# A change to a kernel

A Trainium2 kernel in raw Bass. Each change is traced through the code before it is run; then its result is given, and at the end why.

## The inputs

From the reference program:

~~~python
D_MODEL = 1024
BATCH = 1
SEQ = 256
DEPTH = 2
CTX_LEN = 256
GRID_W = 64
N_EVEN = (DEPTH + 1) // 2
N_ODD = DEPTH // 2
EPS = 1e-6
CONV_W = 3
SSD_HEADS = 8
SSD_HEAD_DIM = 64
SSD_INNER = SSD_HEADS * SSD_HEAD_DIM
SSD_GROUPS = 2
SSD_STATE = 64
SSD_CHUNK = 128
SSD_CONV_DIM = SSD_INNER + 2 * SSD_GROUPS * SSD_STATE
ATT_Q_HEADS = 8
ATT_KV_HEADS = 2
ATT_HEAD_DIM = 64
ATT_BLOCK = 128
WINDOW = 128
ROPE_THETA = 10000.0
ML_HEADS = 8
ML_QK_DIM = 64
ML_V_DIM = 128
ML_CHUNK = 128
ML_INNER = ML_HEADS * ML_V_DIM
ML_QKV = 2 * ML_HEADS * ML_QK_DIM + ML_INNER
N_EXPERTS = 16
N_GROUPS = 4
TOPK_GROUP = 1
TOP_K = 2
D_EXPERT = 512
EVEN_SIZES = (SSD_INNER, SSD_CONV_DIM, 2 * SSD_HEADS, ATT_Q_HEADS * ATT_HEAD_DIM, ATT_KV_HEADS * ATT_HEAD_DIM, ATT_KV_HEADS * ATT_HEAD_DIM)
EVEN_IN = sum(EVEN_SIZES)
EVEN_MIX = SSD_INNER + ATT_Q_HEADS * ATT_HEAD_DIM
ODD_SIZES = (ML_QKV, ML_INNER, 2 * ML_HEADS, 2 * ML_HEADS)
ODD_IN = sum(ODD_SIZES)
~~~

The reference program's inputs, by name, type and shape:

~~~text
x: float32 [1, 256, 1024]
c: float32 [1, 1024]
ctx: float32 [1, 256, 1024]
c_ctx: float32 [1024]
router_w: float32 [1024, 16]
router_b: float32 [16]
norm_mix: float32 [2, 1024]
norm_ffn: float32 [2, 1024]
w_mod: float32 [2, 1024, 6144]
b_mod: float32 [2, 6144]
ev_w_in: float32 [1, 1024, 2064]
ev_conv_w: float32 [1, 3, 768]
ev_conv_b: float32 [1, 768]
ev_dt_bias: float32 [1, 2, 8]
ev_a_log: float32 [1, 2, 8]
ev_d_skip: float32 [1, 8]
ev_ssd_norm: float32 [1, 512]
ev_q_norm: float32 [1, 64]
ev_k_norm: float32 [1, 64]
ev_sink: float32 [1, 8]
ev_w_out: float32 [1, 1024, 1024]
od_w_in: float32 [1, 1024, 3104]
od_conv_w: float32 [1, 3, 2048]
od_conv_b: float32 [1, 2048]
od_igate_b: float32 [1, 2, 8]
od_fgate_b: float32 [1, 2, 8]
od_head_norm: float32 [1, 1024]
od_w_out: float32 [1, 1024, 1024]
moe_w1: float32 [2, 16, 1024, 512]
moe_w3: float32 [2, 16, 1024, 512]
moe_w2: float32 [2, 16, 512, 1024]
~~~

## The kernel

This version passes the check below. Parts that the changes do not touch are left out, as marked.

~~~python
import concourse.bass as bass
from concourse import mybir
from concourse.alu_op_type import AluOpType as ALU
import numpy as np
F32 = mybir.dt.float32
BF16 = mybir.dt.bfloat16
U32 = mybir.dt.uint32
ACT = mybir.ActivationFunctionType
AX = mybir.AxisListType
P = 128
D = 1024
KD = D // P
NT = 4
TOK = NT * P
STREAM = 256
# ... lines 16 to 26 left out
DV = 128
VA = DV + 1
E = 16
FE = 512
KF = FE // P
RMAX = TOK // P
NCOL = RMAX * E
NSLOT = 4
MSLOT = 8
ARENA_SLOTS = range(2, 6)
# ... lines 37 to 41 left out
def hybrid_program(nc, x, c, ctx, c_ctx, router_w, router_b, norm_mix, norm_ffn, w_mod, b_mod,
# ... lines 43 to 47 left out
    def S(name):
        if name not in sems:
            sems[name] = nc.alloc_semaphore(name)
        return sems[name]
# ... lines 52 to 57 left out
    def sb(name, shape, dt=F32):
        return nc.alloc_sbuf_tensor(name, shape, dt)
    ring = sb("ring", [P, NSLOT, 4096])
    xres = sb("xres", [P, NT, D])
    cf = sb("cf", [P, const_f.shape[1]])
    cb = sb("cb", [P, const_b.shape[1]], BF16)
    colsa = sb("colsa", [P, 72])
    colsb = sb("colsb", [P, 64])
    spad = sb("spad", [P, KD, 32])
    bcol = sb("bcol", [P, 4, 2 * MODC])
# ... lines 68 to 74 stand in the diff
    ssdn = sb("ssdn", [P, SSD_IN])
    qkw = sb("qkw", [P, 10, 64])
    hnorm = sb("hnorm", [P, D])
    stat = sb("stat", [P, 64])
# ... lines 79 to 93 stand in the diff
    edesc = cf[:, 144:160]
    tokid = cf[:, 160:164]
# ... lines 96 to 107 stand in the diff
    arena = sb("arena", [P, AREA])
    def view(at, shape, dt=F32):
        n = int(np.prod(shape))
        assert at + n <= AREA, (at + n, AREA)
        v = arena[:, at:at + n]
        names = "abcd"[:len(shape)]
        if len(shape) == 1:
            return v
        return v.rearrange(f"p ({' '.join(names)}) -> p {' '.join(names)}", **dict(zip(names, shape)))
# ... lines 117 to 140 left out
    qT = view(4096, [4, TOK])
    kT2 = view(6144, [2, TOK])
    kdup = view(7168, [NT, 4, 64])
    ptb = [view(16384 + 2048 * i, [4, 2, 2, P]) for i in range(2)]
# ... lines 145 to 154 stand in the diff
    def cols(w, a, b):
        return w[:, a:b].rearrange("(k p) n -> p k n", p=P), (b - a) * KD
# ... lines 157 to 171 left out
    def slot(i, n, k=KD):
        return ring[:, i % NSLOT, 0:k * n].rearrange("p (k n) -> p k n", k=k)
# ... lines 174 to 180 stand in the diff
        if e == 0:
            return int(kind == "w3")
# ... lines 183 to 193 left out
    pe_more, act_more, dve_more, pool_more, sp_more = (counter() for _ in range(5))
    pe, act, dve, pool, sp = nc.tensor, nc.scalar, nc.vector, nc.gpsimd, nc.sync
    def dve_step(ins):
        ins.then_inc(S("dve_step"), 1)
        dve.wait_ge(*dve_more("dve_step"))
    def act_step(ins):
        ins.then_inc(S("act_step"), 1)
        act.wait_ge(*act_more("act_step"))
    def pool_step(ins):
        ins.then_inc(S("pool_step"), 1)
        pool.wait_ge(*pool_more("pool_step"))
# ... lines 205 to 213 left out
    PARAMS = [
# ... lines 215 to 219 left out
    ]
    PARAMS += [
# ... lines 222 to 228 stand in the diff
        (ssdn[:, :], ev_ssd_norm[0].partition_broadcast(P)),
        (qkw[:, 0, :], ev_q_norm[0].partition_broadcast(P)),
        (qkw[:, 8, :], ev_k_norm[0].partition_broadcast(P)),
        (hnorm[:, :], od_head_norm[0].partition_broadcast(P)),
# ... lines 233 to 238 left out
    PARAMS_IN = 16 * len(PARAMS)
    def act_setup():
        act.wait_ge(*act_more("cols_ready"))
        act.activation(stat2[:, 0, 0:16], colsa[:, 32:48], ACT.Exp, scale=-1.0).then_inc(S("c_exp"), 1)
    def act_setup_rest():
        act.wait_ge(S("params"), PARAMS_IN)
        act.activation(rowpar[:, 4:5], rowpar[:, 1:2], ACT.Exp).then_inc(S("c_exp"), 1)
    def pe_setup():
        pe.wait_ge(S("first_params"), 16 * len(FIRST_PARAMS))
        pe.transpose(psum[:, 0, 0:16], rc[0:16, :], ident[0:16, 0:16]).then_inc(S("cols_full"), 1)
    def pe_setup_rest():
        pe.wait_ge(S("params"), PARAMS_IN)
# ... lines 251 to 253 left out
        for b in range(4):
            mm = pe.transpose(psum[:, 5, P + 2 * MODC * b:P + 2 * MODC * (b + 1)], brow[0:2 * MODC, P * b:P * b + P],
                              ident[0:2 * MODC, 0:2 * MODC])
# ... lines 257 to 262 stand in the diff
        dve.wait_ge(*dve_more("cols_ready"))
        dve.wait_ge(*dve_more("c_exp"))
# ... lines 265 to 298 left out
    def act_mod(m):
        act.wait_ge(*act_more("mod_full"))
        if m > 0:
            act.wait_ge(*act_more("modcol_full"))
        act.activation(modrow[:], bank(7), ACT.Copy).then_inc(S("modrow_ready"), 1)
# ... lines 304 to 332 left out
    def act_rstd(n):
        v, y = stat2[:, 0, 0:n], stat2[:, 1, 0:n]
        act.wait_ge(*act_more("var_ready"))
# ... lines 336 to 359 left out
    def act_evac_ht(l, which, tiles, k):
        act.wait_ge(*act_more("ht_full", 1 if k == 0 else 2))
        for dst, src, a, b in ht_halves(l, which, tiles, k):
# ... lines 363 to 397 left out
    def pe_in_even():
        done, at = [], None
        for i, (kind, b, who) in enumerate(IN_EVEN):
# ... lines 401 to 403 left out
            bk = i % 6
            pos = EV0 + {"xbc": b // 4, "dt": 1, "kv": 2, "q": 3, "z": 4}[kind]
            if pos != at:
                weights_here(pos)
                at = pos
# ... lines 409 to 424 left out
        for i, (kind, b, who) in enumerate(IN_EVEN):
# ... lines 426 to 438 left out
    def act_conv():
        for b in range(6):
            act.wait_ge(*act_more("conv_ready"))
            act.activation(xbcT[:, b, :], xbcT[:, b, :], ACT.Silu).then_inc(S("conv_done"), 1)
    def dve_conv(dst, src, wcol, bcol):
        dst = dst.rearrange("p (s n) -> p s n", s=src.shape[1])
# ... lines 445 to 498 left out
    def act_log1p_exp(e):
        act.wait_ge(*act_more("row_dve"))
        act.activation(e, e, ACT.Exp, scale=-1.0).then_inc(S("row_act"), 1)
    def act_log1p_ln(w):
        act.wait_ge(*act_more("row_dve"))
        act.activation(w, w, ACT.Ln).then_inc(S("row_act"), 1)
    def rows(a, q):
# ... lines 506 to 533 left out
    def act_ssd_rows():
# ... lines 535 to 537 left out
        act.wait_ge(*act_more("row_dve"))
# ... lines 539 to 569 left out
    def act_ssd_prepare():
        act.wait_ge(S("qk_normed"), 1)
        for t in range(NT):
            act.wait_ge(*act_more("pre_full"))
            act.activation(xs[:, t, :], bank(t), ACT.Copy).then_inc(S("xs_ready"), 1)
        act.wait_ge(*act_more("pre_full", 6))
        act.activation(eb.rearrange("p s r -> p (s r)"), bank(3, 4 * ROWS), ACT.Copy).then_inc(S("xs_ready"), 1)
# ... lines 577 to 650 left out
    def act_ssd():
        for i in range(8):
            for g in range(2):
                act.wait_ge(*act_more("arg_ready"))
# ... lines 655 to 657 left out
    def dve_ssd():
        for i, (st, d) in enumerate(SSD_ITER):
# ... lines 660 to 665 left out
            if st < 3:
                dve.wait_ge(*dve_more("state_full"))
                for g in range(2):
                    a = slice(64 * g, 64 * g + 64)
                    v = sbd[d][a, 256 * g:256 * g + 256]
                    col = DIR1 * d + 4 * g
# ... lines 672 to 702 left out
    def act_ssd_out():
        for t in range(NT):
            act.wait_ge(*act_more("yz_ready"))
# ... lines 706 to 854 left out
    def act_grow(streams, rows):
        for s in streams:
            for half in range(2):
                act.wait_ge(*act_more("grow_full"))
                act.activation(rows[s][:, 512 * half:512 * half + 512], bank(6 + half), ACT.Copy).then_inc(S("grow_done"), 1)
# ... lines 860 to 923 left out
    def pe_in_odd():
# ... lines 925 to 928 left out
        def transposes(j):
            kind, b = IN_ODD[j]
            pe.wait_ge(S("conv_done"), 6 + j + 1)
            bk = 4 + j % 2
# ... lines 933 to 938 left out
        at = None
        for j, (kind, b) in enumerate(IN_ODD):
            bk = (j + 2) % 4
# ... lines 942 to 946 left out
            if pos != at:
                weights_here(pos)
                at = pos
# ... lines 950 to 971 left out
    def act_in_odd():
        act_log1p_exp(rows(sqo, 2))
        act.wait_ge(*act_more("raw_cleared"))
        act_more("in_full", EVEN_FILLS + 2)
        def silu(j):
            kind, b = IN_ODD[j]
            v = accv[:, j % 4, :] if kind == "v" else (qTo if kind == "q" else kTo)[:, b, :]
            act.wait_ge(*act_more("conv_ready"))
            act.activation(v, v, ACT.Silu).then_inc(S("conv_done"), 1)
        for j, (kind, b) in enumerate(IN_ODD):
# ... lines 982 to 985 left out
            act.wait_ge(*act_more("in_full"))
            if j >= 4:
                act.wait_ge(S("conv_ready"), 6 + j - 3)
            bk = (j + 2) % 4
            if kind == "q":
                act.activation(rawo[:, j % 4, 1, 1:STREAM + 1], bank(bk, STREAM), ACT.Copy).then_inc(S("raw_ready"), 1)
# ... lines 992 to 997 left out
        for n in range(4):
            act.wait_ge(*act_more("in_full"))
            act.activation(og[:, n % 2, 512 * (n // 2):512 * (n // 2) + 512], bank((18 + n) % 4), ACT.Tanh, scale=0.5
                           ).then_inc(S("og_done"), 1)
    def dve_in_odd():
# ... lines 1003 to 1014 left out
        def tok(j):
# ... lines 1016 to 1018 left out
            dst = ktok[:, :, P * b:P * b + P] if kind == "k" else vaug[:, :, b, 0:DV]
            dve.tensor_copy(dst, src).then_inc(S("tok_done"), 1)
        for j, (kind, b) in enumerate(IN_ODD):
# ... lines 1022 to 1043 left out
    def dve_od_rows():
# ... lines 1045 to 1072 left out
        for q in (b, w4, d5):
            last = dve.memset(q[:, 0:STREAM], 0.0)
            dve_step(last) if q is not d5 else last.then_inc(S("row_dve"), 1)
# ... lines 1076 to 1081 left out
    def act_od_rows():
        v, f, b, w4, d5 = (rows(sqo, q) for q in range(5))
        act.wait_ge(*act_more("row_dve"))
# ... lines 1085 to 1087 left out
        act.activation(w4, w4, ACT.Exp, scale=-1.0)
        act.activation(d5, d5, ACT.Exp)
        act.activation(SPA[:, 0:3], SPA[:, 0:3], ACT.Exp).then_inc(S("row_act"), 1)
    def pe_ml_prepare():
# ... lines 1092 to 1102 left out
        for n in range(4):
            t, odd = n // 2, n % 2
# ... lines 1105 to 1189 left out
    def dve_ml():
# ... lines 1191 to 1208 left out
        for i, (st, d) in enumerate(SSD_ITER):
            t = tile_of(st, d)
            if st >= 2:
# ... lines 1212 to 1230 left out
                dst = hacc[:, t - 2, :] if d == first_dir(t) else num
# ... lines 1232 to 1251 left out
    def act_ml():
        for i in range(4):
            for g in range(2):
                act.wait_ge(*act_more("arg_ready"))
# ... lines 1256 to 1275 left out
    def act_ml_out():
        for t in OUT_ORDER:
            act_rstd(H)
            for half in range(2):
                act.wait_ge(*act_more("cat_full"))
                act.activation(catT[:, 4 * half:4 * half + 4, P * (t + 2):P * (t + 3)], bank(2 * t + half).rearrange("p (b n) -> p b n", b=4),
                               ACT.Copy).then_inc(S("cat_act"), 1)
    def rtv(at, shape):
# ... lines 1284 to 1293 stand in the diff
        mm.then_inc(S("score4_full"), 1)
        pe.wait_ge(*pe_more("srow_ready"))
# ... lines 1296 to 1314 left out
        mm.then_inc(S("pos_full"), 1)
# ... lines 1316 to 1324 stand in the diff
        act.wait_ge(S("modcol_full"), 2 * MODC)
        act.activation(modrow[:, 0:n], bank(4, n), ACT.Copy).then_inc(S("srow_ready"), 1)
        act.wait_ge(*act_more("neg_ready"))
        v = rtv(0, [NT, E])[:, 0:len(tiles), :]
        act.activation(v, v, ACT.Exp, scale=-1.0).then_inc(S("sig_exp"), 1)
        for i, t in enumerate(tiles):
            act.wait_ge(*act_more("back_full"))
            act.activation(htok[:, t, :].rearrange("p (b n) -> p b n", b=2), psum[:, 2 * (i % 2):2 * (i % 2) + 2, :], ACT.Copy
# ... lines 1333 to 1345 stand in the diff
        mx, mn, c23 = (rtv(448 + 32 * j, [NT, 4, 2])[:, 0:n] for j in range(3))
# ... lines 1347 to 1353 stand in the diff
        dve.tensor_reduce(sc, bank(5, P * n).rearrange("p (t g r) -> p t r g", t=n, g=4)[:, :, 0:E, :], AX.X, ALU.add
# ... lines 1355 to 1382 left out
        dve.tensor_tensor(maskb[:, 0:n, :], oh1, oh2, ALU.add).then_inc(S("mask_ready"), 1)
# ... lines 1384 to 1391 stand in the diff
            dve_step(dve.tensor_tensor(t16, pos, oh, ALU.mult))
            dve_step(dve.tensor_reduce(p1[:, :, j:j + 1], t16, AX.X, ALU.add))
            dve.tensor_tensor(slot1[:, j, 0:n, :], bc(iotab.unsqueeze(1), n, P), bc(p1[:, :, j:j + 1], n, P), ALU.is_equal
                              ).then_inc(S("dve_step" if j == 0 else "slot1_ready"), 1)
            if j == 0:
# ... lines 1397 to 1406 stand in the diff
        dve_step(dve.scalar_tensor_tensor(p1, q1, -float(P), p1, ALU.mult, ALU.add))
# ... lines 1408 to 1415 stand in the diff
            dve_step(dve.tensor_reduce(one[:, :, j:j + 1], t16, AX.X, ALU.add))
        dve_step(dve.tensor_tensor(s1, one[:, :, 0:1], one[:, :, 1:2], ALU.add))
        dve_step(dve.reciprocal(s1, s1))
# ... lines 1419 to 1428 stand in the diff
        pool.wait_ge(S("hstored"), 16 * (NT * l + n))
    def pool_table(l, tiles):
# ... lines 1431 to 1444 stand in the diff
    def expert_weights(l, kind, e):
        w, landed, n = home(l, load_of(kind, e))
        pe.wait_ge(landed, n)
# ... lines 1448 to 1463 stand in the diff
    def either(eng, l, e, full, narrow):
        with eng.If(long_list(eng, l, e)):
            full(l, e)
# ... lines 1467 to 1496 stand in the diff
        w = expert_weights(l, "w2", e)
# ... lines 1498 to 1511 left out
    def pe_moe(l):
# ... lines 1513 to 1612 stand in the diff
            sp.wait_ge(*wait)
        sp.dma_start(dst, src).then_inc(S(f"w_ready{pos % NSLOT}"), 16)
# ... lines 1615 to 1618 left out
    EXPERT_USES = [(kind, sem) for kind, sem in (("w1", "h1_full"), ("w3", "h3_full"), ("w2", "y_full"))]
    def used_by_moe(l):
        at = {}
        for e in range(E):
            for kind, sem in EXPERT_USES:
                at[load_of(kind, e)] = (sem, E * l + e + 1)
# ... lines 1625 to 1641 left out
    def sp_before(l):
        if l == 0:
            for dst, src in FIRST_PARAMS:
                sp.dma_start(dst, src).then_inc(S("first_params"), 16)
        srcs, base = (before0, 0) if l == 0 else (before1, OD0)
        for i, (src, _) in enumerate(srcs):
            sp_load(base + i, src, free_wait(base + i))
            if l == 0 and i == 2:
                for dst, src in TOKENS:
                    sp.dma_start(dst, src).then_inc(S("tokens_in"), 16)
            if l == 0 and i == NSLOT - 1:
                sp.wait_ge(S("zeroed"), 1)
                for dst, src in PARAMS:
                    sp.dma_start(dst, src).then_inc(S("params"), 16)
    def sp_moe(l):
        order = sorted((load_of(kind, e), kind, e) for kind in ("w1", "w3", "w2") for e in range(E))
        for i, kind, e in order:
            src = expert_src(l, kind, e)
            dst, landed, _ = home(l, i)
            free = arena_free(l, i) if i % MSLOT in ARENA_SLOTS else free_wait(ring_pos(l, i))
            sp.wait_ge(*free)
            sp.dma_start(dst.rearrange("p (k n) -> p k n", k=src.shape[1]), src).then_inc(landed, 16)
    def extra_rounds(eng, l, tiles, body, ahead=None):
        eng.wait_ge(S("rows_ready"), l + 1)
        longest = eng.value_load(flag[0:1, l:l + 1], min_val=0, max_val=TOK)
# ... lines 1667 to 1673 left out
    def extra(l, name):
        return S(f"extra_{name}{l}")
    XPOS = [MOE_BASE[l] + IN_RING for l in range(2)]
    def sp_extra(l, tiles):
        def ahead():
            sp.wait_ge(S("y_full"), E * (l + 1))
        def body(r, e, n):
            sp.wait_ge(S("rows_ready"), l + 1)
            sp.wait_ge(extra(l, "turn"), n + 1)
            for i, kind in enumerate(("w1", "w3", "w2")):
                src = expert_src(l, kind, e)
                dst = ring[:, (XPOS[l] + i) % NSLOT, :].rearrange("p (k n) -> p k n", k=src.shape[1])
                sp.dma_start(dst, src).then_inc(extra(l, "w"), 16)
            sp.wait_ge(S("rows_ready"), l + 1)
            sp.wait_ge(extra(l, "y"), n + 1)
        extra_rounds(sp, l, tiles, body, ahead)
# ... lines 1690 to 1710 stand in the diff
            for j in range(2):
                w = slot(XPOS[l] + j, 512)
                for k in range(KD):
                    mm = pe.matmul(bank(j), xT[0][:, k, :], w[:, k, :], start=k == 0, stop=k == KD - 1)
# ... lines 1715 to 1721 stand in the diff
            for half in range(2):
                for k in range(KF):
                    mm = pe.matmul(bank(2 + half), aT[0][:, k, :], w[:, k, 512 * half:512 * half + 512], start=k == 0, stop=k == KF - 1)
            mm.then_inc(extra(l, "y"), 1)
        extra_rounds(pe, l, tiles, body, lambda: pe_drained(l))
# ... lines 1727 to 1746 stand in the diff
            dve.tensor_copy(yb[0][:, 0:512], bank(2))
            dve.tensor_copy(yb[0][:, 512:1024], bank(3)).then_inc(extra(l, "yout"), 1)
        extra_rounds(dve, l, tiles, body)
    def ybuf(j, i):
        return view(9216 + 1024 * (2 * i + j), [D])
# ... lines 1752 to 1781 stand in the diff
            last = i == len(tiles) - 1
# ... lines 1783 to 1792 left out
    with nc.Block() as block:
        @block.sync
        def _(eng):
# ... lines 1796 to 1801 left out
            for i, t in enumerate(LAT):
                sp.wait_ge(S("comb_done"), NT + i + 1)
                sp.dma_start(out[0, P * i:P * i + P, :], xres[:, t, :]).then_inc(S("stored"), 16)
            sp.wait_ge(S("stored"), 32)
# ... lines 1806 to 1824 left out
        def _(eng):
# ... lines 1826 to 1833 left out
            act.wait_ge(*act_more("raw_cleared"))
# ... lines 1835 to 1909 left out
        def _(eng):
# ... lines 1911 to 1939 left out
            pe_extra(1, LAT)
# ... lines 1941 to 1947 stand in the diff
    f[:, 160:164] = np.arange(P)[:, None] + P * np.arange(NT)
# ... lines 1949 to 1952 left out
    ang = np.concatenate([(pos // 64)[:, None] * inv, (pos // 64)[:, None] * inv,
                          (pos % 64)[:, None] * inv, (pos % 64)[:, None] * inv], axis=1).astype(np.float32)
    cos, sin = np.cos(ang), np.sin(ang)
    sin[:, 0:16] *= -1
# ... lines 1957 to 1966 stand in the diff
    b[:, 2 * P:3 * P] = i[:, None] < i[None, :]
    b[:, 384:896] = np.tile(np.where(i[:, None] > i[None, :], NEG, 0.0), (1, 4))
    b[:, 896:1408] = np.tile(np.where(i[:, None] < i[None, :], NEG, 0.0), (1, 4))
# ... lines 1970 to 1993 left out
~~~

## The check

Each version is built for the chip and then run in the instruction-level simulator with its race detector on. The run must end, and the outputs must be finite and agree with the reference within bounds. A version can fail by a data race, a semaphore race, a deadlock, NaN or inf, wrong values, a read of memory that it has not written, or a refusal by the build. The simulator fills memory that was never written with NaN and refuses most reads of bytes that still belong to an earlier tile.

## Change 1, to the kernel above

~~~diff
--- before.py
+++ after.py
@@ -68,7 +68,6 @@
     modrow = sb("modrow", [P, 512])
     mcol = sb("mcol", [P, 2, 48, 2])
     acol = sb("acol", [P, 2, 2, 2, KD])
-    rw = sb("rw", [P, KD, E])
     rbias = sb("rbias", [P, E])
     rowpar = sb("rowpar", [ROWS, 8])
     brd = sb("brd", [P, 8 + 8])
@@ -79,15 +78,16 @@
     stat2 = sb("stat2", [P, 3, 64])
     zrow = sb("zrow", [P, NCOL], U32)
     idx = sb("idx", [P, NCOL], U32)
-    idxg = sb("idxg", [P, 1], U32)
+    idxg = sb("idxg", [P, 2], U32)
+    idxl = sb("idxl", [P, 6, E], U32)
     flag = sb("flag", [1, 2], U32)
     cnts = sb("cnts", [1, 2 * (E + 1)], U32)
     rt = sb("rt", [P, 816])
     rw32 = sb("rw32", [P, KD, 32])
     tok32 = sb("tok32", [P, NT], U32)
+    pair32 = sb("pair32", [P, 2, NT], U32)
     maskb = sb("maskb", [P, NT, E], BF16)
     gatew = sb("gatew", [P, NT, 2])
-    rowy = sb("rowy", [P, NT, 2], U32)
     rowi = sb("rowi", [P, NT, 2], U32)
     ident = cf[:, 0:P]
     eiota = cf[:, 128:144]
@@ -96,12 +96,14 @@
     ones = cf[:, 164:164 + P]
     cosb = cf[:, 292:292 + 128].rearrange("p (t n) -> p t n", t=2)
     sinb = cf[:, 420:420 + 128].rearrange("p (t n) -> p t n", t=2)
+    listsum = cf[0:3 * E, 548:596].rearrange("p (l e) -> p l e", l=3)
+    listadd = cf[:, 596:602]
     identb = cb[:, 0:P]
     onesb = cb[:, P:2 * P]
     upper = cb[:, 2 * P:3 * P]
     decmask = [cb[:, 384 + 512 * d:384 + 512 * (d + 1)] for d in range(2)]
     iotab = cb[:, 2432:2432 + P]
-    tokparts = cb[:, 2560:2560 + 2 * NT].rearrange("p (t a) -> p t a", t=NT)
+    tokparts = cb[:, 2560:2560 + 6 * NT].rearrange("p (j t a) -> p j t a", j=2, t=NT)
     attmask = [cb[:, 1408 + 512 * i:1408 + 512 * (i + 1)] for i in range(2)]
     room = (nc.sbuf_bytes_remaining() if callable(nc.sbuf_bytes_remaining) else nc.sbuf_bytes_remaining) // 4
     AREA = room - 64
@@ -145,10 +147,10 @@
     pbuf = [view(20480 + 512 * i, [TOK]) for i in range(3)]
     att = view(23296, [4, NT * H])
     slot1 = view(8192, [512]).bitcast(BF16).rearrange("p (j t s) -> p j t s", j=2, t=NT)
-    tokat = view(8704, [128]).bitcast(BF16).rearrange("p (j t a e) -> p j t a e", j=2, t=NT, a=2)
+    tokat = view(8704, [192]).bitcast(BF16).rearrange("p (j t a e) -> p j t a e", j=2, t=NT, a=3)
     hdram = [nc.dram_tensor(f"hdram{l}", [n, D], F32, kind="Internal").ap() for l, n in enumerate((TOK, STREAM))]
-    ydram = [nc.dram_tensor(f"ydram{l}", [n * E, D], F32, kind="Internal").ap() for l, n in enumerate((TOK, STREAM))]
-    table = [nc.dram_tensor(f"table{l}", [NCOL * P, 1], U32, kind="Internal").ap() for l in range(2)]
+    ydram = [nc.dram_tensor(f"ydram{l}", [2 * n, D], F32, kind="Internal").ap() for l, n in enumerate((TOK, STREAM))]
+    table = [[nc.dram_tensor(f"table{l}{a}", [NCOL * P, 1], U32, kind="Internal").ap() for a in "xy"] for l in range(2)]
     psum = nc.alloc_psum_tensor("psum", [P, 8, 512], F32)
     def bank(b, n=512):
         return psum[:, b, 0:n]
@@ -174,7 +176,9 @@
     def expert_src(l, kind, e):
         w = {"w1": moe_w1, "w3": moe_w3, "w2": moe_w2}[kind][l]
         we = w[e] if isinstance(e, int) else w[bass.ds(e, 1)].rearrange("a d n -> (a d) n")
-        return we.rearrange("(k p) n -> p k n", p=P)
+        if kind == "w2":
+            return we.rearrange("(g p k) n -> p g (k n)", g=2, p=P)
+        return we.rearrange("(p k) n -> p k n", p=P)
     def load_of(kind, e):
         if kind == "w2":
             return 3 * E - 1 if e == E - 1 else 3 * e + 4
@@ -222,7 +226,7 @@
         (r1[0:16, :], norm_mix.rearrange("l (b n) -> (l b) n", n=P)),
         (r1[16:32, :], norm_ffn.rearrange("l (b n) -> (l b) n", n=P)),
         (brow[0:2 * MODC, :], b_mod.rearrange("l (c n) -> (l c) n", n=512)),
-        (rw[:, :, :], router_w.rearrange("(k p) e -> p k e", p=P)),
+        (rw32[:, :, 0:E], router_w.rearrange("(k p) e -> p k e", p=P)),
         (rbias[:, :], router_b.partition_broadcast(P)),
         (brd[:, 0:8], ev_d_skip[0].partition_broadcast(P)),
         (brd[:, 8:16], ev_sink[0].partition_broadcast(P)),
@@ -257,6 +261,7 @@
         mm.then_inc(S("cols_full"), 1)
     def dve_setup():
         dve_step(dve.memset(spad[:], 0.0))
+        dve_step(dve.memset(rw32[:], 0.0))
         dve.memset(rowpar[:], 0.0).then_inc(S("zeroed"), 1)
         dve.wait_ge(*dve_more("cols_full"))
         dve.tensor_copy(colsa[:, 32:48], psum[:, 0, 0:16]).then_inc(S("cols_ready"), 1)
@@ -1284,10 +1289,13 @@
         n = int(np.prod(shape))
         names = "abcd"[:len(shape)]
         return rt[:, at:at + n].rearrange(f"p ({' '.join(names)}) -> p {' '.join(names)}", **dict(zip(names, shape)))
+    HALF = P // 2
+    lrow = view(3072, [6, P])[0:3 * E]
+    NOWHERE = 1e6
     def pe_router(l, tiles):
         n = P * len(tiles)
         c0 = P * tiles[0]
-        pe.wait_ge(S("zeroed"), 2)
+        pe.wait_ge(S("params"), PARAMS_IN)
         for k in range(KD):
             j = 32 * (k % 4)
             mm = pe.matmul(psum[j:j + 32, 4, 0:n], rw32[:, k, :], hT[:, k, c0:c0 + n], start=k < 4, stop=k >= 4)
@@ -1316,9 +1324,14 @@
         pe.wait_ge(*pe_more("slot1_ready"))
         for j in range(2):
             for i in range(len(tiles)):
-                mm = pe.matmul(psum[:, 7, 0:2 * E], slot1[:, j, i, :], tokat[:, j, i, :, :].rearrange("p a e -> p (a e)"),
+                mm = pe.matmul(psum[0:3 * E, 7, 0:P], tokat[:, j, i, :, :].rearrange("p a e -> p (a e)"), slot1[:, j, i, :],
                                start=j == 0 and i == 0, stop=j == 1 and i == len(tiles) - 1)
         mm.then_inc(S("table_full"), 1)
+        for bk, g0, g1 in ((3, 0, 4), (2, 4, 6)):
+            pe.wait_ge(*pe_more("lrow_ready"))
+            for g in range(g0, g1):
+                mm = pe.matmul(psum[:, bk, E * g:E * (g + 1)], lrow[:, g, :], listsum[:, max(0, g - 3), :], start=True, stop=True)
+            mm.then_inc(S("table_full"), 1)
     def act_router(l, tiles):
         n = P * len(tiles)
         act.wait_ge(*act_more("score4_full"))
@@ -1333,13 +1346,16 @@
                            ).then_inc(S("back_act"), 1)
             act.wait_ge(*act_more("back_act"))
             act.dma_start(hdram[l][P * i:P * i + P, :], htok[:, t, :]).then_inc(S("hstored"), 16)
+        act.wait_ge(S("lrow_ready"), 2 * l + 1)
+        act.activation(lrow[:, 4, :], psum[0:3 * E, 7, 0:P], ACT.Copy)
+        act.activation(lrow[:, 5, :].rearrange("p (h n) -> p h n", h=2),
+                       psum[0:3 * E, 7, 0:HALF].unsqueeze(1).broadcast_to([3 * E, 2, HALF]), ACT.Copy).then_inc(S("lrow_ready"), 1)
     def dve_router_setup():
-        dve_step(dve.memset(rw32[:], 0.0))
-        dve.wait_ge(S("params"), PARAMS_IN)
         dve_step(dve.tensor_copy(tok32[:], tokid))
+        for j in range(2):
+            dve_step(dve.tensor_scalar(pair32[:, j, :], tokid, 2.0, 2.0 + j, ALU.mult, ALU.add))
         dve_step(dve.memset(zrow[:], 0))
-        dve_step(dve.memset(cnts[:], 0))
-        dve.tensor_copy(rw32[:, :, 0:E], rw[:]).then_inc(S("zeroed"), 1)
+        dve.memset(cnts[:], 0).then_inc(S("zeroed"), 1)
     def dve_router(l, tiles):
         n = len(tiles)
         sc, bi, mb, oh1, oh2, t16, u16 = (rtv(64 * j, [NT, E])[:, 0:n] for j in range(7))
@@ -1347,7 +1363,7 @@
         gs, eq, gsel = (rtv(544 + 16 * j, [NT, 4])[:, 0:n] for j in range(3))
         one, p1, e1, q1, r1_ = (rtv(600 + 8 * j, [NT, 2])[:, 0:n] for j in range(5))
         s1, s2, big = (rtv(640 + 8 * j, [NT, 1])[:, 0:n] for j in range(3))
-        cmax = rtv(800, [1])
+        cmax = rtv(808, [1])
         def bc(v, *shape):
             return v.broadcast_to([P, *shape])
         dve.wait_ge(*dve_more("scol_full"))
@@ -1384,8 +1400,8 @@
         for j, oh in enumerate((oh1, oh2)):
             dve_step(dve.tensor_tensor(t16, bc(eiota.unsqueeze(1), n, E), oh, ALU.mult))
             dve_step(dve.tensor_reduce(e1[:, :, j:j + 1], t16, AX.X, ALU.add))
-            for a in range(2):
-                dve_step(dve.tensor_tensor(tokat[:, j, 0:n, a, :], oh, bc(tokparts[:, 0:n, a:a + 1], n, E), ALU.mult))
+            dve_step(dve.tensor_tensor(tokat[:, j, 0:n], oh.unsqueeze(2).broadcast_to([P, n, 3, E]),
+                                       tokparts[:, j, 0:n].unsqueeze(3).broadcast_to([P, n, 3, E]), ALU.mult))
         dve.wait_ge(*dve_more("pos_full"))
         pos = psum[:, 6, 0:E * n].rearrange("p (t e) -> p t e", t=n)
         for j, oh in enumerate((oh1, oh2)):
@@ -1397,10 +1413,17 @@
                 dve.wait_ge(*dve_more("dve_step"))
         dve_step(dve.tensor_copy(cnts[0:1, (E + 1) * l:(E + 1) * l + E], psum[0:1, 6, E * NT:E * NT + E]))
         dve_step(dve.tensor_reduce(cmax, psum[:, 6, E * NT:E * NT + E], AX.X, ALU.max))
-        dve_step(dve.memset(idx[:, E:E + 1], 0))
         dve.wait_ge(*dve_more("table_full"))
-        dve_step(dve.tensor_copy(rt[:, 704:704 + 2 * E], psum[:, 7, 0:2 * E]))
-        dve.tensor_tensor(idx[:, 0:E], rt[:, 704:704 + E], rt[:, 704 + E:704 + 2 * E], ALU.add).then_inc(S("idx_in"), 1)
+        dve.tensor_copy(lrow[:, 0:4, :].rearrange("p g (a i) -> p g a i", a=4),
+                        psum[0:3 * E, 7, 0:P].rearrange("p (g i) -> p g i", g=4).unsqueeze(2).broadcast_to([3 * E, 4, 4, 32])
+                        ).then_inc(S("lrow_ready"), 1)
+        for bk, g0, g1 in ((3, 0, 4), (2, 4, 6)):
+            dve.wait_ge(*dve_more("table_full"))
+            lists = psum[:, bk, E * g0:E * g1].rearrange("p (l e) -> p l e", e=E)
+            fix = rtv(704, [6, E])[:, g0:g1]
+            dve_step(dve.tensor_scalar(fix, lists, 0.0, NOWHERE, ALU.is_equal, ALU.mult))
+            dve_step(dve.tensor_tensor(fix, fix, listadd[:, g0:g1].unsqueeze(2).broadcast_to([P, g1 - g0, E]), ALU.add))
+            dve.tensor_tensor(idxl[:, g0:g1], fix, lists, ALU.add).then_inc(S("idx_in"), 1)
         dve_step(dve.tensor_scalar(q1, p1, float(P), None, ALU.is_ge))
         for r in range(2, RMAX):
             dve_step(dve.scalar_tensor_tensor(q1, p1, float(P * r), q1, ALU.is_ge, ALU.add))
@@ -1408,8 +1431,6 @@
         dve_step(dve.scalar_tensor_tensor(q1, q1, float(E), e1, ALU.mult, ALU.add))
         dve_step(dve.scalar_tensor_tensor(r1_, p1, float(NCOL), q1, ALU.mult, ALU.add))
         dve_step(dve.tensor_copy(rowi[:, 0:n, :], r1_))
-        dve_step(dve.scalar_tensor_tensor(r1_, q1, float(P), p1, ALU.mult, ALU.add))
-        dve_step(dve.tensor_copy(rowy[:, 0:n, :], r1_))
         dve.tensor_copy(flag[:, l:l + 1], cmax[0:1, :]).then_inc(S("rows_ready"), 1)
         for j, oh in enumerate((oh1, oh2)):
             dve_step(dve.tensor_tensor(t16, sc, oh, ALU.mult))
@@ -1419,10 +1440,8 @@
         dve_step(dve.tensor_tensor(gatew[:, 0:n, :], one, bc(s1, n, 2), ALU.mult))
     def pool_zero(l):
         pool.wait_ge(S("zeroed"), 2)
-        pool.dma_start(table[l].rearrange("(p n) a -> p (n a)", p=P), zrow[:]).then_inc(S("dram_zeroed"), 16)
-        pool.wait_ge(S("params"), PARAMS_IN)
-        rest = ydram[l][0:E * P, :].rearrange("(e h r) n -> h r e n", e=E, h=2)[1]
-        pool.dma_start(rest, hnorm[0:HALF, :].unsqueeze(1).broadcast_to([HALF, E, D])).then_inc(S("dram_zeroed"), 16)
+        for t in table[l]:
+            pool.dma_start(t.rearrange("(p n) a -> p (n a)", p=P), zrow[:]).then_inc(S("dram_zeroed"), 16)
     def pool_dispatch(l, tiles):
         n = len(tiles)
         pool.wait_ge(S("dram_zeroed"), 32 * (l + 1))
@@ -1431,14 +1450,23 @@
         n = len(tiles)
         for i in range(n):
             for j in range(2):
-                pool.indirect_dma_start(table[l], bass.IndirectOffsetOnAxis(ap=rowi[:, i, j:j + 1], axis=0),
-                                        tok32[:, i:i + 1], None).then_inc(S(f"scattered{l}"), 16)
-        pool.wait_ge(S(f"scattered{l}"), 32 * n)
-        pool.dma_start(idx[:], table[l].rearrange("(p n) a -> p (n a)", p=P)).then_inc(S(f"scattered{l}"), 16)
-        pool.wait_ge(S(f"scattered{l}"), 32 * n + 16)
-    xg = [view(1024 * i, [D]) for i in range(2)]
-    xT = [view(2048 + 1024 * i, [KD, P]) for i in range(2)]
-    sil = [view(4096 + 512 * i, [FE]) for i in range(2)]
+                for t, v in ((table[l][0], tok32[:, i:i + 1]), (table[l][1], pair32[:, j, i:i + 1])):
+                    pool.indirect_dma_start(t, bass.IndirectOffsetOnAxis(ap=rowi[:, i, j:j + 1], axis=0), v, None
+                                            ).then_inc(S(f"scattered{l}"), 16)
+        pool.wait_ge(S(f"scattered{l}"), 64 * n)
+        for t, v in zip(table[l], (idx[:], idy)):
+            pool.dma_start(v, t.rearrange("(p n) a -> p (n a)", p=P)).then_inc(S(f"scattered{l}"), 16)
+        pool.wait_ge(S(f"scattered{l}"), 64 * n + 32)
+        pool_step(pool.tensor_copy(idyf, idy))
+        pool_step(pool.tensor_scalar(idyt, idyf, 0.0, NOWHERE, ALU.is_equal, ALU.mult))
+        pool_step(pool.tensor_scalar(idyf, idyf, -2.0, None, ALU.add))
+        pool_step(pool.tensor_tensor(idyf, idyf, idyt, ALU.add))
+        pool_step(pool.tensor_copy(idy, idyf))
+    idy = rt[:, 0:NCOL].bitcast(U32)
+    idyf, idyt = rt[:, 64:64 + NCOL], rt[:, 128:128 + NCOL]
+    NX = 3
+    xq = [view(1024 * i, [D]) for i in range(NX)]
+    xT = [view(3072 + 1024 * i, [KD, P]) for i in range(2)]
     ah = [view(5120 + 512 * i, [FE]) for i in range(2)]
     aT = [view(6144 + 512 * i, [KF, P]) for i in range(2)]
     yb = [view(7168 + 1024 * i, [D]) for i in range(2)]
@@ -1448,16 +1476,9 @@
         return w.rearrange("p (k n) -> p k n", k=KD if kind != "w2" else KF)
     def half_count(l, e):
         return 16 * (E // 2 * l + e // 2 + 1)
-    def pe_xt(l, e):
-        b = e % 2
-        pe.wait_ge(S(f"gathered{b}"), half_count(l, e))
-        if e > 0:
-            pe.wait_ge(S("xt_act"), E * l + e)
-            pe.wait_ge(S("xt_dve"), E * l + e)
-        for k in range(KD):
-            mm = pe.transpose(psum[:, 4 + k // 4, P * (k % 4):P * (k % 4) + P], xg[b][:, P * k:P * k + P], ident)
-        mm.then_inc(S("xt_full"), 1)
-    HALF = P // 2
+    def gathered(l, e):
+        in_layer = len(range(e % NX, E, NX))
+        return S(f"gathered{e % NX}"), 64 * (in_layer * l + e // NX + 1)
     def long_list(eng, l, e):
         i = (E + 1) * l + e
         return eng.value_load(cnts[0:1, i:i + 1], min_val=0, max_val=TOK) > HALF
@@ -1467,30 +1488,34 @@
         with eng.Else():
             narrow(l, e)
         eng.end_ifs()
+    def hbank(e, j):
+        return 4 * (e % 2) + j
     def pe_h(l, e, narrow=False):
         b = e % 2
         for j, (kind, done, free) in enumerate((("w1", "h1_full", "sil_done"), ("w3", "h3_full", "a_done"))):
             w = expert_weights(l, kind, e)
             if j == 0:
-                pe.wait_ge(S("xt_act"), E * l + e + 1)
-                pe.wait_ge(S("xt_dve"), E * l + e + 1)
-            if e > 0:
-                pe.wait_ge(S(free), E * l + e)
+                pe.wait_ge(S("xt_done"), E * l + e + 1)
+            if e > 1:
+                pe.wait_ge(S(free), E * l + e - 1)
             for k in range(KD):
                 if narrow:
                     for g in range(2):
-                        mm = pe.matmul(psum[64 * g:64 * g + 64, j, 0:256], xT[b][:, k, 0:64], w[:, k, 256 * g:256 * g + 256],
+                        mm = pe.matmul(psum[64 * g:64 * g + 64, hbank(e, j), 0:256], xT[b][:, k, 0:64], w[:, k, 256 * g:256 * g + 256],
                                        start=k == 0, stop=k == KD - 1)
                 else:
-                    mm = pe.matmul(bank(j), xT[b][:, k, :], w[:, k, :], start=k == 0, stop=k == KD - 1)
+                    mm = pe.matmul(bank(hbank(e, j)), xT[b][:, k, :], w[:, k, :], start=k == 0, stop=k == KD - 1)
             mm.then_inc(S(done), 1)
+    def ah_block(v, k, narrow):
+        g, odd = (0, k) if narrow else (k // 2, k % 2)
+        return v[:, 256 * g:256 * g + 256].rearrange("p (n k) -> p k n", k=2)[:, odd, :]
     def pe_at(l, e, narrow=False):
         b = e % 2
         pe.wait_ge(S("a_done"), E * l + e + 1)
         if e > 0:
             pe.wait_ge(S("at_done"), E * l + e)
         for k in range(2 if narrow else KF):
-            mm = pe.transpose(psum[:, 6, P * k:P * k + P], ah[b][:, P * k:P * k + P], ident)
+            mm = pe.transpose(psum[:, 6, P * k:P * k + P], ah_block(ah[b], k, narrow), ident)
         mm.then_inc(S("at_full"), 1)
     def pe_y(l, e, narrow=False):
         b = e % 2
@@ -1513,100 +1538,89 @@
         def both(stage, e):
             either(pe, l, e, stage, lambda l, e: stage(l, e, narrow=True))
         pe.wait_ge(S("rows_ready"), l + 1)
-        pe_xt(l, 0)
         for e in range(E):
             both(pe_h, e)
             if e > 0:
                 both(pe_y, e - 1)
-            if e < E - 1:
-                pe_xt(l, e + 1)
             both(pe_at, e)
         both(pe_y, E - 1)
     def flat(v):
         return v.rearrange("p k n -> p (k n)")
     def act_moe(l):
-        def xt(e):
-            act.wait_ge(S("xt_full"), E * l + e + 1)
-            if e >= 2:
-                act.wait_ge(S("h3_full"), E * l + e - 1)
-            act.activation(flat(xT[e % 2][:, 0:4, :]), bank(4), ACT.Copy).then_inc(S("xt_act"), 1)
         def y(e):
             act.wait_ge(S("y_full"), E * l + e + 1)
             if e >= 2:
-                act.wait_ge(S(f"ystored{e % 2}"), 2 * half_count(l, e - 2))
+                act.wait_ge(S(f"ystored{e % 2}"), half_count(l, e - 2))
             act.activation(yb[e % 2][:, 0:512], bank(2), ACT.Copy).then_inc(S("y_act"), 1)
-        xt(0)
         for e in range(E):
             act.wait_ge(S("h1_full"), E * l + e + 1)
             if e >= 2:
-                act.wait_ge(S("a_done"), E * l + e - 1)
-            act.activation(sil[e % 2], bank(0), ACT.Silu).then_inc(S("sil_done"), 1)
+                act.wait_ge(S("at_full"), E * l + e - 1)
+            act.activation(ah[e % 2], bank(hbank(e, 0)), ACT.Silu).then_inc(S("sil_done"), 1)
             if e > 0:
                 y(e - 1)
-            if e < E - 1:
-                xt(e + 1)
         y(E - 1)
     def dve_moe(l):
         def xt(e):
-            dve.wait_ge(S("xt_full"), E * l + e + 1)
+            dve.wait_ge(*gathered(l, e))
             if e >= 2:
                 dve.wait_ge(S("h3_full"), E * l + e - 1)
-            dve.tensor_copy(flat(xT[e % 2][:, 4:8, :]), bank(5)).then_inc(S("xt_dve"), 1)
+            dve.transpose(xT[e % 2].rearrange("p k (g i) -> p g k i", g=4),
+                          xq[e % NX].rearrange("p (g j k) -> p g k j", g=4, k=KD)).then_inc(S("xt_done"), 1)
         def y(e):
             dve.wait_ge(S("y_full"), E * l + e + 1)
             if e >= 2:
-                dve.wait_ge(S(f"ystored{e % 2}"), 2 * half_count(l, e - 2))
+                dve.wait_ge(S(f"ystored{e % 2}"), half_count(l, e - 2))
             dve.tensor_copy(yb[e % 2][:, 512:1024], bank(3)).then_inc(S("y_dve"), 1)
         xt(0)
+        xt(1)
         for e in range(E):
             b = e % 2
             dve.wait_ge(S("sil_done"), E * l + e + 1)
             dve.wait_ge(S("h3_full"), E * l + e + 1)
-            if e >= 2:
-                dve.wait_ge(S("at_full"), E * l + e - 1)
-            dve.tensor_tensor(ah[b], sil[b], bank(1), ALU.mult).then_inc(S("a_done"), 1)
+            dve.tensor_tensor(ah[b], ah[b], bank(hbank(e, 1)), ALU.mult).then_inc(S("a_done"), 1)
+            if e < E - 2:
+                xt(e + 2)
             if e > 0:
                 y(e - 1)
-            if e < E - 1:
-                xt(e + 1)
             dve.wait_ge(S("at_full"), E * l + e + 1)
             if e >= 2:
                 dve.wait_ge(S("y_full"), E * l + e - 1)
             dve.tensor_copy(flat(aT[b]), bank(6)).then_inc(S("at_done"), 1)
         y(E - 1)
-    def gather_x(l, b, col, sem, free=None, n=P):
-        if free is not None:
-            name, v = free
-            v = v if isinstance(v, int) else pool.to_reg(v)
-        pool.wait_ge(S("idx_in"), l + 1)
-        if free is not None:
-            pool.wait_ge(name, v)
-        pool.indirect_dma_start(xg[b][0:n, :], None, hdram[l], bass.IndirectOffsetOnAxis(ap=col[0:n, :], axis=0)
-                                ).then_inc(S(sem), 16)
+    def xrows(l):
+        return hdram[l].rearrange("t (a n) -> (t a) n", a=4)
+    def yhalves(l):
+        return ydram[l].rearrange("r (h n) -> (r h) n", h=2)
+    def scatter_y(l, rows, src, col):
+        return pool.indirect_dma_start(rows, bass.IndirectOffsetOnAxis(ap=col, axis=0), src, None,
+                                       bounds_check=rows.shape[0] - 1, oob_is_err=False)
     def pool_moe(l):
-        gather_x(l, 0, idx[:, 0:1], "gathered0")
-        def y_store(l, e, n=P):
+        def x(e):
+            if e >= NX:
+                pool.wait_ge(S("xt_done"), E * l + e - NX + 1)
+            for g in range(4):
+                pool.indirect_dma_start(xq[e % NX][:, 256 * g:256 * g + 256], None, xrows(l),
+                                        bass.IndirectOffsetOnAxis(ap=idxl[:, g, e:e + 1], axis=0),
+                                        bounds_check=xrows(l).shape[0] - 1, oob_is_err=False
+                                        ).then_inc(S(f"gathered{e % NX}"), 16)
+        def y_store(l, e, narrow=False):
             pool.wait_ge(S("y_act"), E * l + e + 1)
             pool.wait_ge(S("y_dve"), E * l + e + 1)
-            dst = ydram[l][e * P:e * P + n, :]
-            src = yb[e % 2]
-            if n == HALF:
-                for h in range(2):
-                    pool.dma_start(dst[:, 512 * h:512 * h + 512], src[64 * h:64 * h + 64, 0:512]
-                                   ).then_inc(S(f"ystored{e % 2}"), 16)
+            if narrow:
+                dma = scatter_y(l, yhalves(l), yb[e % 2][:, 0:512], idxl[:, 5, e:e + 1])
             else:
-                for h in range(2):
-                    pool.dma_start(dst[:, 512 * h:512 * h + 512], src[:, 512 * h:512 * h + 512]
-                                   ).then_inc(S(f"ystored{e % 2}"), 16)
-        def x(l, e, n=P):
-            free = (S("xt_full"), E * l + e - 1) if e > 1 else None
-            gather_x(l, e % 2, idx[:, e:e + 1], f"gathered{e % 2}", free, n=n)
+                dma = scatter_y(l, ydram[l], yb[e % 2], idxl[:, 4, e:e + 1])
+            dma.then_inc(S(f"ystored{e % 2}"), 16)
+        pool.wait_ge(S("idx_in"), 2 * l + 1)
+        for e in range(2 + NX):
+            x(e)
         for e in range(E):
-            if e < E - 1:
-                either(pool, l, e + 1, x, lambda l, e: x(l, e, HALF))
+            if e + 2 + NX < E:
+                x(e + 2 + NX)
             if e > 0:
-                either(pool, l, e - 1, y_store, lambda l, e: y_store(l, e, HALF))
-        either(pool, l, E - 1, y_store, lambda l, e: y_store(l, e, HALF))
+                either(pool, l, e - 1, y_store, lambda l, e: y_store(l, e, narrow=True))
+        either(pool, l, E - 1, y_store, lambda l, e: y_store(l, e, narrow=True))
     def sp_load(pos, src, wait=None):
         dst = ring[:, pos % NSLOT, 0:src.shape[1] * src.shape[2]].rearrange("p (k n) -> p k n", k=src.shape[1])
         if wait is not None:
@@ -1690,21 +1704,27 @@
     def pool_extra(l, tiles):
         def ahead():
             for b in range(2):
-                pool.wait_ge(S(f"ystored{b}"), 2 * 16 * 8 * (l + 1))
-                pool.wait_ge(S(f"gathered{b}"), 16 * 8 * (l + 1))
+                pool.wait_ge(S(f"ystored{b}"), 16 * 8 * (l + 1))
             pool_table(l, tiles)
         def body(r, e, n):
-            pool.tensor_copy(idxg[:, 0:1], idx[:, bass.ds(r * E + e, 1)]).then_inc(extra(l, "turn"), 1)
-            gather_x(l, 0, idxg[:, 0:1], f"extra_gathered{l}", (extra(l, "turn"), n + 1))
+            pool.tensor_copy(idxg[:, 0:1], idx[:, bass.ds(r * E + e, 1)])
+            pool.tensor_copy(idxg[:, 1:2], idy[:, bass.ds(r * E + e, 1)]).then_inc(extra(l, "turn"), 1)
+            turn = pool.to_reg(n + 1)
+            pool.wait_ge(S("rows_ready"), l + 1)
+            pool.wait_ge(extra(l, "turn"), turn)
+            pool.indirect_dma_start(xq[0], None, hdram[l], bass.IndirectOffsetOnAxis(ap=idxg[:, 0:1], axis=0)
+                                    ).then_inc(extra(l, "gathered"), 16)
+            pool.wait_ge(S("rows_ready"), l + 1)
             pool.wait_ge(extra(l, "yout"), n + 1)
-            pool.dma_start(ydram[l][bass.ds((r * E + e) * P, P), :], yb[0]).then_inc(extra(l, "stored"), 16)
+            scatter_y(l, ydram[l], yb[0], idxg[:, 1:2]).then_inc(extra(l, "stored"), 16)
             pool.wait_ge(extra(l, "stored"), n * 16 + 16)
         extra_rounds(pool, l, tiles, body, ahead)
     def pe_extra(l, tiles):
         def body(r, e, n):
             pe.wait_ge(extra(l, "gathered"), n * 16 + 16)
             for k in range(KD):
-                mm = pe.transpose(psum[:, 4 + k // 4, P * (k % 4):P * (k % 4) + P], xg[0][:, P * k:P * k + P], ident)
+                mm = pe.transpose(psum[:, 4 + k // 4, P * (k % 4):P * (k % 4) + P],
+                                  xq[0].rearrange("p (n k) -> p k n", k=KD)[:, k, :], ident)
             mm.then_inc(extra(l, "xt"), 1)
             pe.wait_ge(extra(l, "w"), n * 48 + 48)
             pe.wait_ge(extra(l, "xtout"), n + 1)
@@ -1715,7 +1735,7 @@
             mm.then_inc(extra(l, "h"), 1)
             pe.wait_ge(extra(l, "a"), n + 1)
             for k in range(KF):
-                mm = pe.transpose(psum[:, 6, P * k:P * k + P], ah[0][:, P * k:P * k + P], ident)
+                mm = pe.transpose(psum[:, 6, P * k:P * k + P], ah_block(ah[0], k, False), ident)
             mm.then_inc(extra(l, "at"), 1)
             pe.wait_ge(extra(l, "atout"), n + 1)
             w = slot(XPOS[l] + 2, D, KF)
@@ -1727,20 +1747,18 @@
     def pe_drained(l):
         pe.wait_ge(S("y_act"), E * (l + 1))
         pe.wait_ge(S("y_dve"), E * (l + 1))
-        pe.wait_ge(S("xt_act"), E * (l + 1))
-        pe.wait_ge(S("xt_dve"), E * (l + 1))
     def act_extra(l, tiles):
         def body(r, e, n):
             act.wait_ge(extra(l, "xt"), n + 1)
             act.activation(flat(xT[0][:, 0:4, :]), bank(4), ACT.Copy)
             act.activation(flat(xT[0][:, 4:8, :]), bank(5), ACT.Copy).then_inc(extra(l, "xtout"), 1)
             act.wait_ge(extra(l, "h"), n + 1)
-            act.activation(sil[0], bank(0), ACT.Silu).then_inc(extra(l, "sil"), 1)
+            act.activation(ah[0], bank(0), ACT.Silu).then_inc(extra(l, "sil"), 1)
         extra_rounds(act, l, tiles, body)
     def dve_extra(l, tiles):
         def body(r, e, n):
             dve.wait_ge(extra(l, "sil"), n + 1)
-            dve.tensor_tensor(ah[0], sil[0], bank(1), ALU.mult).then_inc(extra(l, "a"), 1)
+            dve.tensor_tensor(ah[0], ah[0], bank(1), ALU.mult).then_inc(extra(l, "a"), 1)
             dve.wait_ge(extra(l, "at"), n + 1)
             dve.tensor_copy(flat(aT[0]), bank(6)).then_inc(extra(l, "atout"), 1)
             dve.wait_ge(extra(l, "y"), n + 1)
@@ -1752,30 +1770,22 @@
     COMB = [0, NT]
     def pool_combine(l, tiles):
         for b in range(2):
-            pool.wait_ge(S(f"ystored{b}"), 2 * 16 * 8 * (l + 1))
-        longest = pool.value_load(flag[0:1, l:l + 1], min_val=0, max_val=TOK)
-        with pool.If(longest > P):
-            pool_gather_y(l, tiles, ydram[l])
-        with pool.Else():
-            pool_gather_y(l, tiles, ydram[l][0:E * P, :])
-        pool.end_ifs()
-    def pool_gather_y(l, tiles, src):
+            pool.wait_ge(S(f"ystored{b}"), 16 * 8 * (l + 1))
         for i in range(len(tiles)):
-            for j in range(2):
-                pool.indirect_dma_start(ybuf(j, i), None, src, bass.IndirectOffsetOnAxis(ap=rowy[:, i, j:j + 1], axis=0)
-                                        ).then_inc(S(f"yback{i}"), 16)
+            pool.dma_start(view(9216 + 2048 * i, [2 * D]), ydram[l].rearrange("(t p j) n -> t p (j n)", p=P, j=2)[i]
+                           ).then_inc(S(f"yback{i}"), 16)
     def pool_combine_add(tiles):
         for i, t in enumerate(tiles[:-1]):
             pool.wait_ge(*pool_more("y_gated"))
             pool.tensor_tensor(xres[:, t, :], xres[:, t, :], ybuf(0, i), ALU.add).then_inc(S("comb_done"), 1)
     def act_combine(l, tiles):
         for i in range(len(tiles)):
-            act.wait_ge(*act_more(f"yback{i}", 32))
+            act.wait_ge(*act_more(f"yback{i}", 16))
             act.activation(ybuf(0, i), ybuf(0, i), ACT.Copy, scale=gatew[:, i, 0:1]).then_inc(S("y1_scaled"), 1)
     def dve_combine(l, tiles):
         dve.wait_ge(S("grow_done"), GROW_AFTER[l][1])
         for i, t in enumerate(tiles):
-            dve.wait_ge(*dve_more(f"yback{i}", 32))
+            dve.wait_ge(*dve_more(f"yback{i}", 16))
             dve.wait_ge(*dve_more("y1_scaled"))
             y = ybuf(0, i)
             dve_step(dve.scalar_tensor_tensor(y, ybuf(1, i), gatew[:, i, 1:2], y, ALU.mult, ALU.add))
@@ -1941,7 +1951,7 @@
             pe_grow(1, 1, (0,))
     return len(sems)
 def constants():
-    f = np.zeros((P, 548), np.float32)
+    f = np.zeros((P, 602), np.float32)
     f[:, 0:P] = np.eye(P)
     f[:, 128:144] = np.arange(E)
     f[:, 144:160] = E - np.arange(E)
@@ -1957,10 +1967,19 @@
     sin[:, 32:48] *= -1
     f[:, 292:420] = cos.reshape(2, P, 64).transpose(1, 0, 2).reshape(P, 128)
     f[:, 420:548] = sin.reshape(2, P, 64).transpose(1, 0, 2).reshape(P, 128)
-    b = np.zeros((P, 2560 + 2 * NT), np.float32)
+    for l, (token, choice) in enumerate(((4, 0), (2, 1), (4, 2))):
+        for part, scale in enumerate((token, token, choice)):
+            f[E * part:E * (part + 1), 548 + E * l:548 + E * (l + 1)] = scale * np.eye(E)
+    f[:, 596:600] = (np.arange(P) // 32 - 4)[:, None]
+    f[:, 600] = -2
+    f[:, 601] = np.arange(P) // 64 - 4
+    b = np.zeros((P, 2560 + 6 * NT), np.float32)
     b[:, 2432:2560] = np.arange(P)
-    b[:, 2560::2] = P * np.arange(NT)
-    b[:, 2561::2] = np.arange(P)[:, None]
+    for j in range(2):
+        at = 2560 + 3 * NT * j
+        b[:, at:at + 3 * NT:3] = P * np.arange(NT)
+        b[:, at + 1:at + 3 * NT:3] = np.arange(P)[:, None] + 1
+        b[:, at + 2:at + 3 * NT:3] = j
     i = np.arange(P)
     b[:, 0:P] = np.eye(P)
     b[:, P:2 * P] = 1.0
~~~

### Trace

1. The diff, in order.
 - `rw` is dropped; `idxg` widens; `idxl`, `pair32` are new; `rowy` is dropped; `cf` gains 54 columns and `cb` 16.
 - `tokat` gets three parts; `ydram` becomes `[2n, D]`; `table` becomes a pair.
 - `expert_src` has new row layouts; the router weight loads straight into `rw32`, whose memset moves to `dve_setup`.
 - The router puts the table transposed in bank 7, `lrow` at arena 3072, and lists in banks 3 and 2. Semaphores: `lrow_ready`, `table_full`, `idx_in`.
 - `dve_router_setup` loses its `params` wait; `pool_zero` and `pool_table` use two tables; `idy` lives in `rt`.
 - Experts: `xq` has three slots, DVE transposes, hidden banks are 0/1/4/5, SiLU is in place in `ah`, y is scattered.
 - Extra rounds, combine and constants follow.

2. Space. Per partition: -512 (`rw`), -32 (`rowy`), +4, +384, +32, +216, +32 = +124 bytes. The arena shrinks by about 31 words; growth is small.

3. `rw32`. Is the memset before the load? `dve_step(dve.memset(rw32[:], 0.0))` precedes the memset carrying `zeroed`; SP waits `zeroed` 1 before PARAMS. PE now waits `PARAMS_IN`. Closed.

4. Removed `params` wait on DVE. `tok32` and `pair32` read `tokid` in `cf`. `pe_setup` uses `ident`, also in `cf`, after `first_params`, and DVE waits `cols_full` from it. The other PARAMS on DVE are reached through the second `cols_full` or `c_exp`; those waits are left out in part. `zeroed` still reaches 2 on the `cnts` memset.

5. Numbers in the list. `tokparts` holds 128t, p+1 and j, all exact in bf16 (384 = 3·128). Bank 7 receives 48 rows by 128 slots.
 - `listsum` 0 gives 4(token+1); adding p//32-4 gives 4·token+a, the row of `xrows`.
 - `listsum` 1 gives 2(token+1)+j-2, the row of `ydram`.
 - `listsum` 2 gives 4(token+1)+2j+p//64-4, the row of `yhalves`.
 - An empty slot gives 0, hence about 1e6, beyond `bounds_check`, so it is skipped.

6. DVE transpose. In the gather, partition 32a+i, quarter g holds token 32g+i, columns 256a to 256a+255, since `lrow` group g repeats slots 32g..32g+31 over a. A 32x32 block maps `xq[32a+i, 256g+8j+k]` to `xT[32a+j, k, 32g+i]`, which is x of token 32g+i at feature 8(32a+j)+k. `"(p k) n -> p k n"` agrees. The Trainium skill says VectorE transposes exactly in 32x32 blocks. Skipped slots keep older arena bytes and only affect token columns that are never stored. Whether all those bytes were written before depends on left-out views.

7. w2: `"(g p k) n"` puts feature 256g+2p+k in block 2g+k. Full `ah_block(k)` takes 256(k//2)+2n+k%2. Narrow takes c = 2n+k on partitions 64g+m. Both match.

8. Router semaphores. DVE raises `lrow_ready` to 1; ACT waits `2 * l + 1`, then raises it to 2. PE waits 1, then 2; layer 1 uses 3 and 4. `table_full` rises three times and DVE waits three times. ACT reads bank 7 only after DVE's copy has finished, so those two do not collide.

9. Is bank 3 free when PE writes the first lists? ACT's back copies read `psum[:, 2 * (i % 2):2 * (i % 2) + 2, :]`; the last tile (i=3, and i=1 in layer 1) uses banks 2 and 3. PE's write to bank 3 waits only for DVE's `lrow_ready`, which follows `table_full`. ACT's own `lrow_ready` comes after its back loop, so bank 2 is covered; bank 3 is covered if PE or DVE waits on the last `back_act`. The lines between `srow_ready` and `pos_full` on PE, and 1355 to 1382 on DVE, are left out. The suspicion stays open: the printed lines show no order here. The skill's PSUM page makes such a meeting a collision.

10. `lrow` over the arena. It takes 3072 to 3840; `xq` ends at 3072. `xT[0]` is written by DVE after the last `table_full`, so PE has read `lrow` by then. Gathers may start after the first `idx_in` and touch only 0 to 3071. What older tile lies at 3072 is left out.

11. `idx_in`: Pool waits `2 * l + 1`, enough for groups 0 to 3. Groups 4 and 5 are used in `y_store`, after `y_dve`, which DVE issues after the second list. VectorE is strict FIFO. Closed.

12. Gather ring. Slot 0 serves six experts per layer, slots 1 and 2 five. `gathered(0,3)` is slot 0 at 128; `gathered(1,0)` is 64·7 = 448. Four DMAs of 16 give 64 each, and the wait is for the complete sum. `x(3)` waits `xt_done` 1. `x(5)` waits 3, from DVE iteration 0 after `a_done`.

13. Expert loop. e=0: h in banks 0/1, at. e=1: h in 4/5, y(0). e=2: banks 0/1 again, waiting `sil_done` 1 and `a_done` 1. Middle, e=8: ACT waits `at_full` 7 before rewriting `ah[0]`; DVE a(8), xt(10), y(7). y(7) waits for the store of 5, issued in Pool iteration 6, after `x(11)`, which needs xt(8) from DVE iteration 6. Last, e=15: no xt, then y(15). No cycle.

14. Stores. One DMA per expert, so `half_count` of 16 fits; the total per parity is 128. Every token and choice has one `ydram` row, written in round 0 or an extra round. Combine reads row 2(128t+p)+j into 9216+2048i, which is `ybuf(0, i)` followed by `ybuf(1, i)`; 16 per tile matches both waits.

15. `pool_step` inside `pool_table`. Its count is static (five steps), while `ahead` presumably runs only when the longest list exceeds 128. If Pool uses `pool_step` again after layer 0 and the branch was skipped, it would wait for increments that never came. The body of `extra_rounds` and the other uses are left out, so nothing is shown. The other semaphores raised there are per layer.

16. `idy` in `rt[0:64]` overlaps `sc`. DVE's last read of `sc` precedes `dve_moe`, and Pool reaches `pool_table` after all `ystored`. `fix` ends at 800 and `cmax` is at 808 of 816. Closed.

17. Weighing. Index algebra, counts and reuse of `ah`, `xT`, banks 0 to 6 and `yb` all close. Two points among those that rest on unseen lines: bank 3 against ACT's last back copy (a possible data race, met first), and static `pool_step` counts under a branch (a possible hang). Neither is proven by printed lines, and the other bank handovers are explicitly ordered. The riskiest new access is the bank 3 write; the closing line could be a `back_act` wait among the left-out ones. A narrow forecast of a pass, with a data race next.

Verdict before the run: it passes the check (chance of passing: 56 in 100).

### Result

The version passed the check.

## Why change 1 passed

A near version failed with a data race:

~~~text
PsumBankConflict: PSUM bank conflict (core 0): Activation READ(psum) and the earlier DVE READ(psum) both use PSUM bank 7, partitions 0-31, and nothing orders them: the earlier instruction is DVE instruction #518 and engine Activation is only synchronized with DVE instructions through #515.
Prior Instruction I-3951 : DVE TensorCopy wait:S[table_full]>=1 out=[dt.float32@arena_set:[[25616, 48], [1, 512]]] in=[dt.float32@psum_set+3584:[[4096, 48], [32, 4], [0, 4], [1, 32]]]  update:S[lrow_ready]++1
[cut]
~~~

From that version to this one (the hunks that bear on the fault; 5 others are left out):

~~~diff
--- before.py
+++ after.py
@@ -1346,5 +1347,5 @@
             act.wait_ge(*act_more("back_act"))
             act.dma_start(hdram[l][P * i:P * i + P, :], htok[:, t, :]).then_inc(S("hstored"), 16)
-        act.wait_ge(S("table_full"), 2 * l + 1)
+        act.wait_ge(S("lrow_ready"), 2 * l + 1)
         act.activation(lrow[:, 4, :], psum[0:3 * E, 7, 0:P], ACT.Copy)
         act.activation(lrow[:, 5, :].rearrange("p (h n) -> p h n", h=2),
~~~

The place where a near version broke is the double read of bank 7. After PE's first `table_full`, DVE copies `psum[0:3 * E, 7, 0:P]` into `lrow[:, 0:4, :]`, and ACT reads the same 48 partitions for `lrow[:, 4, :]` and `lrow[:, 5, :]`.

The near version let ACT start on `act.wait_ge(S("table_full"), 2 * l + 1)`, the same increment that releases DVE. Its message names DVE's copy, I-3951, waiting `S[table_full]>=1`, and an Activation read of bank 7, partitions 0-31, with nothing between them. Here ACT waits `act.wait_ge(S("lrow_ready"), 2 * l + 1)`. The first `lrow_ready` of each layer comes from DVE's copy, on completion: 1, then 3. ACT raises it to 2, then 4, and PE waits each value in turn, so no cycle forms.

The deciding rule is in the message and the Trainium skill's PSUM page: two engines in one bank and 32-partition quadrant collide, reads against reads included. The other five hunks of the near diff are left out here; the message names only this pair of reads.

On a chip. No chip run of this version is shown, and a pass in the simulator leaves that open.

The trace in hindsight. The forecast was right. Step 8 decided it: `lrow_ready` 1 and 3 come from DVE's copy, ACT makes them 2 and 4, so "those two do not collide". Recounted: +124 bytes, `gathered` 128 and 448, `xt_done` 1 and 3, 128 per `ystored` parity.

Step 9, bank 3 against ACT's last back copy, rested on left-out lines; the clean race detector settles it for this program in the simulator, without showing which wait orders it. Step 10's older tiles and step 4's waits rested on left-out lines too. Step 15's doubt about `pool_step` under a skipped branch is settled only for the branch outcomes this run took; other outcomes are not run.

To carry over. When a change makes ScalarE and VectorE both read one fresh matmul result, check that one waits for the other's completion, and not only for the matmul: reads of one PSUM bank and quadrant collide.
